# A change to a kernel

A Trainium2 kernel in Tile. Each change is traced through the code before it is run; then its result is given, and at the end why.

## The inputs

From the reference program:

~~~python
D_MODEL = 1024
BATCH = 1
SEQ = 256
DEPTH = 2
N_MIXERS = 2
N_POOL_GROUPS = 4
POOL_GROUP = D_MODEL // N_POOL_GROUPS
POOL_WINDOWS = (2, 4, 8, 16)
N_HEADS = 16
QK_NOPE = 64
QK_ROPE = 32
V_HEAD = 64
Q_LORA = D_MODEL // 4
KV_LORA = D_MODEL // 8
ROPE_THETA = 10000.0
D_FF = 11 * D_MODEL // 4
Q_BLOCK = 128
EPS = 1e-6
N_MOD = 9
N_POOL_LAYERS = (DEPTH + 1) // 2
N_MLA_LAYERS = DEPTH // 2
ATTN_SCALE = (QK_NOPE + QK_ROPE) ** -0.5
kernel_name = "hybrid_pool_mla_macaron_encoder"
_drawn_inputs = setup_inputs
def setup_inputs(seed: int = 0) -> dict:
    key = jax.random.key(seed)
    ks = jax.random.split(key, 20)
    n = jax.random.normal
    f32 = jnp.float32
    return {
        "x": n(ks[0], (BATCH, SEQ, D_MODEL), f32),
        "c": n(ks[1], (BATCH, D_MODEL), f32),
        "ada_w": n(ks[2], (DEPTH, D_MODEL, N_MOD * D_MODEL), f32) * (0.5 * D_MODEL ** -0.5),
        "ada_b": n(ks[3], (DEPTH, N_MOD * D_MODEL), f32) * 0.01,
        "norm_g": 1.0 + 0.05 * n(ks[4], (DEPTH, 6, D_MODEL), f32),
        "ffn_w_in": n(ks[5], (DEPTH, 2, D_MODEL, 2 * D_FF), f32) * D_MODEL ** -0.5,
        "ffn_w_out": n(ks[6], (DEPTH, 2, D_FF, D_MODEL), f32) * D_FF ** -0.5,
        "pool_w": n(ks[7], (N_POOL_LAYERS, N_POOL_GROUPS, POOL_GROUP, POOL_GROUP), f32) * POOL_GROUP ** -0.5,
        "pool_b": n(ks[8], (N_POOL_LAYERS, N_POOL_GROUPS, POOL_GROUP), f32) * 0.01,
        "pool_scale": 1.0 + 0.05 * n(ks[9], (N_POOL_LAYERS, D_MODEL), f32),
        "mla_w_in": n(ks[10], (N_MLA_LAYERS, D_MODEL, Q_LORA + KV_LORA + QK_ROPE), f32) * D_MODEL ** -0.5,
        "mla_q_norm": 1.0 + 0.05 * n(ks[11], (N_MLA_LAYERS, Q_LORA), f32),
        "mla_kv_norm": 1.0 + 0.05 * n(ks[12], (N_MLA_LAYERS, KV_LORA), f32),
        "mla_w_uq": n(ks[13], (N_MLA_LAYERS, Q_LORA, N_HEADS, QK_NOPE + QK_ROPE), f32) * Q_LORA ** -0.5,
        "mla_w_uk": n(ks[14], (N_MLA_LAYERS, KV_LORA, N_HEADS, QK_NOPE), f32) * KV_LORA ** -0.5,
        "mla_w_uv": n(ks[15], (N_MLA_LAYERS, KV_LORA, N_HEADS, V_HEAD), f32) * KV_LORA ** -0.5,
        "mla_w_o": n(ks[16], (N_MLA_LAYERS, N_HEADS * V_HEAD, D_MODEL), f32) * (N_HEADS * V_HEAD) ** -0.5,
    }
def setup_inputs(seed=0):
    import zlib
    import numpy as np
    out = dict(_drawn_inputs(seed))
    spreads = {}
    factors = {'pool_b': 4.215, 'mla_q_norm': 5.6}
    for name, (base, spread) in spreads.items():
        noise = np.random.default_rng([zlib.crc32(name.encode()), seed]).standard_normal(out[name].shape)
        drawn = base * np.exp(spread * noise) if base else spread * noise
        out[name] = __import__('jax').numpy.asarray(drawn.astype(out[name].dtype))
    for name, factor in factors.items():
        out[name] = (out[name] * factor).astype(out[name].dtype)
    return out
~~~

## The kernel

This version passes the check below. Parts that the changes do not touch are left out, as marked.

~~~python
import math
from contextlib import ExitStack
import numpy as np
import concourse.bass as bass
import concourse.tile as tile
from concourse import mybir
from concourse.masks import make_identity
from concourse._compat import with_exitstack
F32 = mybir.dt.float32
F32R = mybir.dt.float32r
AF = mybir.ActivationFunctionType
ALU = mybir.AluOpType
AX = mybir.AxisListType
P = 128
D = 1024
S = 256
NT = S // P
KD = D // P
# ... lines 19 to 25 left out
GW = D // NG
# ... lines 27 to 32 left out
def kernel_body(
# ... lines 34 to 36 left out
    c_in: bass.AP,
    ada_w: bass.AP,
    ada_b: bass.AP,
    norm_g: bass.AP,
# ... lines 41 to 56 left out
):
    nc = tc.nc
    PSUM = bass.MemoryType.PSUM
    cpool = ctx.enter_context(tc.tile_pool(name="const", bufs=1))
    hlp = ctx.enter_context(tc.tile_pool(name="hl", bufs=N_HL))
    rawp = ctx.enter_context(tc.tile_pool(name="raw", bufs=N_RAW))
    rowp = ctx.enter_context(tc.tile_pool(name="row", bufs=2))
    smallp = ctx.enter_context(tc.tile_pool(name="small", bufs=2))
    statp = ctx.enter_context(tc.tile_pool(name="stat", bufs=4))
    psum = ctx.enter_context(tc.tile_pool(name="psum", bufs=2, space=PSUM))
    def hl_tile(name, dt=F32R):
        return hlp.tile([P, 2048], dt, tag="hl", name=name)
    def raw_tile(name):
        return rawp.tile([P, 2048], F32, tag="raw", name=name)
    def tr_tile(name):
        return psum.tile([P, 512], F32, tag="tr", name=name)
    def acc_tile(t, name):
        return [psum.tile([P, 512], F32, tag=f"acc{t}{hf}", name=f"{name}_{hf}", bufs=1) for hf in range(2)]
    def hT_tile(t, part, name):
        return rowp.tile([P, KD, P], F32R, tag=f"hT{part}{t}", name=name, bufs=1)
    def split(h, lo, src):
        nc.scalar.copy(h, src)
        nc.vector.tensor_sub(lo, src, h.bitcast(F32))
    def mm3(ps, lh, ll, rh, rl, first, last):
        nc.tensor.matmul(ps, lhsT=lh, rhs=rh, start=first, stop=False)
        nc.tensor.matmul(ps, lhsT=lh, rhs=rl, start=False, stop=False)
        nc.tensor.matmul(ps, lhsT=ll, rhs=rh, start=False, stop=last)
    def warm(n, tag, bufs):
        scratch = psum.tile([P, 512], F32, tag=tag, name="warm", bufs=bufs)
        def more(n):
            for _ in range(n):
                nc.tensor.matmul(scratch[:, 0:P], lhsT=ident, rhs=ident, start=True, stop=True)
# ... lines 89 to 95 stand in the diff
    ident = cpool.tile([P, P], F32, name="ident")
    make_identity(nc, ident)
    ones_raw = rowp.tile([P, 512], F32, tag="hs", name="ones_raw", bufs=4)[:, 0:P]
    nc.vector.memset(ones_raw, 1.0)
    ones_r = cpool.tile([P, P], F32R, name="ones")
    nc.vector.tensor_copy(ones_r, ones_raw)
# ... lines 102 to 127 stand in the diff
                ada_b[1:2, :].rearrange("l (r p) -> (l r) p", p=P),
                mla_q_norm.rearrange("l (r p) -> (l r) p", p=P),
                mla_kv_norm.rearrange("l (r p) -> (l r) p", p=P),
            ],
            C_B + 72,
        )
    class Bulk:
        def __init__(self):
            self.tasks = []
            self.loaded = 0
            self.highs = 0
            self.done = 0
            self.fin = []
            self.after = []
        def add(self, key, load, high, low):
            self.tasks.append((key, load, high, low))
        def index(self, key):
            return next((i for i, t in enumerate(self.tasks) if t[0] == key), -1)
        def advance(self):
            while self.loaded < len(self.tasks):
                out = sum(t[3] is not None for t in self.tasks[self.done : self.loaded])
                if out >= N_RAW:
# ... lines 150 to 183 left out
        def until(self, key):
            i = self.index(key)
            while self.done <= i:
                self.step()
# ... lines 188 to 191 left out
        def finish_pe(self, n=99):
            self.after += [f() for f in self.fin[:n]]
            self.fin = self.fin[n:]
        def finish(self, n=99):
            self.finish_pe(n)
            for f in self.after:
                f()
            self.after = []
    bulk = Bulk()
    def split_work(name, st, put, width=2048):
        def high(lo_=0, hi_=width):
            if lo_ == 0:
                st.append(hl_tile(f"{name}H"))
            nc.scalar.copy(st[1][:, lo_:hi_], st[0][:, lo_:hi_])
        put_done = []
        def low(lo_=0, hi_=width, engine=nc.vector):
            if not put_done:
                st.append(hl_tile(f"{name}L"))
            raw, h, lo = st
            engine.tensor_sub(lo[:, lo_:hi_], raw[:, lo_:hi_], h[:, lo_:hi_].bitcast(F32))
            if not put_done:
                put_done.append(put(h, lo))
        return high, low
    mods = {}
    held = {}
    def ada_vector(layer, m, finish, hold=None, prefetch=None):
        st = {}
        wv = ada_w[layer].rearrange("(p k) n -> p k n", k=KD)
        def load(q):
            def go():
                if q == 1 and prefetch is not None:
                    prefetch()
                raw = raw_tile(f"ada{layer}{m}{q}")
                nc.sync.dma_start(
                    raw.rearrange("p (k n) -> p k n", k=2), wv[:, 2 * q : 2 * q + 2, m * D : (m + 1) * D]
                )
                st[q] = raw
            return go
        def compute(q):
            def go(j0=0, j1=2, n0=0, n1=D):
                rv = st[q].rearrange("p (k n) -> p k n", k=2)
                if q == 0 and j0 == 0:
                    st["acc"] = rowp.tile([P, D], F32, tag="acc", name=f"aacc{layer}{m}", bufs=3)
                acc = st["acc"]
                for j in range(j0, j1):
                    ada_step(acc[:, n0:n1], rv[:, j, n0:n1], 2 * q + j)
                if q == 3 and j1 == 2:
                    if hold is None:
                        bulk.fin += finish.parts(acc) if hasattr(finish, "parts") else [lambda: finish(acc)]
                    else:
                        held[hold] = lambda *args: finish(acc, *args)
            return go
        return [(("ada", layer, m, q), load(q), None, compute(q)) for q in range(4)]
    def ada_half(layer, m, hf, accs, pieces=(1, 1)):
        st = {}
        wv = ada_w[layer].rearrange("(p k) n -> p k n", k=KD)
        c0 = m * D + hf * 512
        def load(q):
            def go():
                raw = raw_tile(f"adah{m}{hf}{q}")
                rv = raw.rearrange("p (k n) -> p k n", k=4)
                for k in range(0, 4, 4 // pieces[q]):
                    ks = slice(k, k + 4 // pieces[q])
                    nc.sync.dma_start(rv[:, ks, :], wv[:, 4 * q + ks.start : 4 * q + ks.stop, c0 : c0 + 512])
                st[q] = raw
            return go
        def compute(q):
            def go():
                rv = st.pop(q).rearrange("p (k n) -> p k n", k=4)
                if m not in accs:
                    accs[m] = rowp.tile([P, D], F32, tag="acc", name=f"aacc{layer}{m}", bufs=3)
                acc = accs[m][:, hf * 512 : (hf + 1) * 512]
                for j in range(4):
                    ada_step(acc, rv[:, j, :], 4 * q + j)
                if q == 1:
# ... lines 267 to 272 stand in the diff
        else:
            nc.vector.scalar_tensor_tensor(acc, w, sc[:, k : k + 1], acc, op0=ALU.mult, op1=ALU.add)
    def finish_cols(layer, m, js=range(KD)):
        def go(acc, ps=None):
            ps = tr_tile(f"ps_mod{layer}{m}") if ps is None else ps
            j0, n = js[0], len(js)
            for j in js:
                nc.tensor.matmul(
                    ps[:, j : j + 1],
                    lhsT=acc[:, (j - j0) * P : (j - j0 + 1) * P],
                    rhs=ones[:, 0:1],
                    start=True,
                    stop=True,
                )
            if (layer, m) not in mods:
                mods[layer, m] = cpool.tile([P, KD], F32, name=f"mod{layer}{m}")
            col = mods[layer, m][:, j0 : j0 + n]
            b = C_B + layer * 72 + m * KD + j0
            def after():
                nc.vector.tensor_add(col, ps[:, j0 : j0 + n], cols[:, b : b + n])
                if m % 3 == 1:
                    g = (layer * 6 + 2 * (m // 3)) * KD + j0
                    nc.vector.scalar_tensor_tensor(col, col, 1.0, cols[:, g : g + n], op0=ALU.add, op1=ALU.mult)
            return after
        return go
    def finish_turned(layer, m):
        def parts(acc):
            def part(hf):
                ps = tr_tile(f"ps_turn{layer}{m}{hf}")
                for j in range(4):
                    c0 = (hf * 4 + j) * P
                    nc.tensor.transpose(ps[:, j * P : (j + 1) * P], acc[:, c0 : c0 + P], ident)
                if hf == 0:
                    mods[layer, m] = cpool.tile([P, KD], F32, name=f"mod{layer}{m}")
                col = mods[layer, m]
                def after():
                    nc.vector.reduce_sum(col[:, hf * 4 : hf * 4 + 4], ps.rearrange("p (j q) -> p j q", j=4), axis=AX.X)
                    if hf == 1:
                        b = C_B + layer * 72 + m * KD
                        nc.vector.tensor_add(col, col, cols[:, b : b + KD])
                        if m % 3 == 1:
                            g = (layer * 6 + 2 * (m // 3)) * KD
                            nc.vector.scalar_tensor_tensor(
                                col, col, 1.0, cols[:, g : g + KD], op0=ALU.add, op1=ALU.mult
                            )
                return after
# ... lines 319 to 321 left out
        finish.parts = parts
        return finish
    def shift_scale(layer, sub, held_ones=()):
        pieces = []
        for m in (3 * sub, 3 * sub + 1):
            hold = m in held_ones
            pieces += ada_vector(layer, m, (finish_cols if hold else finish_turned)(layer, m), (layer, m) if hold else None)
        return pieces
    def reduce_held(layer, m, *bank):
        return held.pop((layer, m))(*bank)
    def gate(layer, sub, hold=None, in_parts=True):
        m = 3 * sub + 2
        rows = []
        def prefetch():
            for hf in range(2):
                for ap in (
                    ada_b[layer : layer + 1, m * D + hf * 512 : m * D + (hf + 1) * 512],
                    norm_g[layer, 2 * sub + 1 : 2 * sub + 2, hf * 512 : (hf + 1) * 512],
                ):
                    r = rowp.tile([P, 512], F32, tag="bc", name="bc", bufs=4)
                    nc.sync.dma_start(r, ap.to_broadcast([P, 512]))
                    rows.append(r)
        def half(acc, dst, hf, ps, halves=None, staged=None):
            sl = slice(hf * 512, (hf + 1) * 512)
# ... lines 346 to 348 left out
            else:
                for i, part in enumerate(halves):
                    nc.tensor.matmul(ps, lhsT=ones_r, rhs=part, start=i == 0, stop=i == 1)
            if staged is not None:
                staged.append(lambda: nc.scalar.copy(dst[:, sl], ps))
            def after():
                nc.vector.tensor_add(dst[:, sl], ps if staged is None else dst[:, sl], rows[2 * hf])
                nc.vector.scalar_tensor_tensor(
                    dst[:, sl], dst[:, sl], 1.0, rows[2 * hf + 1], op0=ALU.add, op1=ALU.mult
                )
            return after
        def row_tile():
            mods[layer, m] = rowp.tile([P, D], F32, tag="G", name=f"G{layer}{sub}", bufs=1)
            return mods[layer, m]
        def finish(acc, banks, staged=None):
            dst = row_tile()
            afters = [half(acc, dst, hf, banks[hf], staged=staged) for hf in range(2)]
            def after(halves):
                for hf in halves:
                    afters[hf]()
            return after
        def parts(acc):
            st = []
            def part(hf):
                if hf == 0:
                    st.append(row_tile())
                return half(acc, st[0], hf, tr_tile(f"ps_row{layer}{m}{hf}"), splits[hf])
            splits = [None, None]
            for hf in range(2) if in_parts else ():
                pair = [rowp.tile([P, 512], F32R, tag="hs", name=f"row{x}", bufs=4) for x in "HL"]
# ... lines 379 to 381 left out
        finish.parts = parts
        return ada_vector(layer, m, finish, hold, prefetch)
    def rstd(ss, k):
        ms = statp.tile([P, 1], F32, tag="ms", name="ms")
        nc.vector.scalar_tensor_tensor(ms, ss[:, 0:1], float(k * EPS), ss[:, 1:2], op0=ALU.add, op1=ALU.add)
        r = statp.tile([P, 1], F32, tag="r", name="r")
        nc.gpsimd.tensor_tensor(r, ms, mhalf, op=ALU.pow)
        return r
    def sumsq_half(ss, src, hf, scale):
        junk = rowp.tile([P, 512], mybir.dt.bfloat16, tag="junk", name="junk", bufs=1)
        nc.scalar.activation(
            junk, src, AF.Square, scale=scale, accum_out=ss[:, hf : hf + 1]
# ... lines 394 to 396 left out
        for hf in range(2):
            sumsq_half(ss, y[hf], hf, (1.0 / 32.0) / weight)
        return ss
    def post_norm(t, y, weight, G, early=(0, 1), ss=None):
        tmp = rowp.tile([P, D], F32, tag="xr", name=f"tmp{t}")
# ... lines 402 to 404 left out
        r = rstd(ss, 1.0 / (weight * weight))
# ... lines 406 to 408 left out
    def post_add(t, y, norm, G, last=False):
        r, tmp, early = norm
        s2 = None if last else statp.tile([P, 2], F32, tag="ss", name="s2")
        for hf in range(2):
            sl = slice(hf * 512, (hf + 1) * 512)
            if hf in early:
                nc.vector.scalar_tensor_tensor(xt[t][:, sl], tmp[:, sl], r, xt[t][:, sl], op0=ALU.mult, op1=ALU.add)
            else:
                nc.vector.scalar_tensor_tensor(tmp[:, sl], y[hf], r, G[:, sl], op0=ALU.mult, op1=ALU.mult)
                nc.vector.tensor_add(xt[t][:, sl], xt[t][:, sl], tmp[:, sl])
            if last:
                nc.sync.dma_start(out[0, t * P : (t + 1) * P, sl], xt[t][:, sl])
            else:
                sumsq_half(s2, xt[t][:, sl], hf, 1.0 / 32.0)
# ... lines 423 to 425 left out
    def pre_xr(t, s2):
        return pre_scale(t, rstd(s2, 1.0))
    def pre_scale(t, r):
        xr = rowp.tile([P, D], F32, tag="xr", name=f"xr{t}")
        nc.scalar.activation(xr[:, 0:512], xt[t][:, 0:512], AF.Copy, scale=r)
        nc.vector.tensor_scalar(xr[:, 512:1024], xt[t][:, 512:1024], r, None, op0=ALU.mult)
        return xr
    def turn_half(t, hf, xr, ps=None):
        ps = tr_tile(f"ps_h{t}{hf}") if ps is None else ps
        for j in range(4):
            kk = hf * 4 + j
            nc.tensor.transpose(ps[:, j * P : (j + 1) * P], xr[:, kk * P : (kk + 1) * P], ident)
        return ps
    def mod_half(t, hf, ps, hT, layer, sub, on_act):
        A, B = mods[layer, 3 * sub + 1], mods[layer, 3 * sub]
        hh, hl = hT
        pv = ps.rearrange("p (j q) -> p j q", j=4)
        h = rowp.tile([P, 512], F32, tag="hs", name=f"hs{t}{hf}", bufs=4)
        hv = h.rearrange("p (j q) -> p j q", j=4)
        bsl = slice(hf * 4, hf * 4 + 4)
        if on_act:
            for j in range(4):
                kk = hf * 4 + j
                nc.scalar.activation(
                    hv[:, j, :], pv[:, j, :], AF.Identity, bias=B[:, kk : kk + 1], scale=A[:, kk : kk + 1]
                )
        else:
            for j in range(4):
                kk = hf * 4 + j
                nc.vector.tensor_scalar(
                    hv[:, j, :], pv[:, j, :], A[:, kk : kk + 1], B[:, kk : kk + 1], op0=ALU.mult, op1=ALU.add
                )
        def high():
            if on_act:
                nc.vector.tensor_copy(hh[:, bsl, :], hv)
            else:
                nc.scalar.copy(hh[:, bsl, :], hv)
        def low():
            nc.vector.tensor_sub(hl[:, bsl, :], hv, hh[:, bsl, :].bitcast(F32))
        return high, low, h
# ... lines 466 to 468 left out
    def pre(t, xr, layer, sub, mid=nop, banks=(None, None)):
        hT = new_hT(t)
        h0, l0, _ = mod_half(t, 0, turn_half(t, 0, xr, banks[0]), hT, layer, sub, True)
        h1, l1, _ = mod_half(t, 1, turn_half(t, 1, xr, banks[1]), hT, layer, sub, False)
# ... lines 473 to 477 left out
        return hT
    class FFN:
# ... lines 480 to 484 left out
        def load_in(self, raw, c, q):
            wi = ffn_w_in[self.layer, self.fi].rearrange("(k p) (u n) -> p k u n", p=P, u=2)
            rv = raw.rearrange("p (k u n) -> p k u n", k=4, u=2)
            for u in range(2):
                nc.sync.dma_start(rv[:, :, u, :], wi[:, 4 * q : 4 * q + 4, u, c * CW : (c + 1) * CW])
        def task_in(self, c, q):
            st = []
            def load():
                raw = raw_tile(f"wi{c}{q}")
                self.load_in(raw, c, q)
                st.append(raw)
            def put(h, lo):
                self.wi[c, q] = (h.rearrange("p (k n) -> p k n", k=4), lo.rearrange("p (k n) -> p k n", k=4))
            return (("wi", self.layer, self.fi, c, q), load, *split_work(f"wi{c}{q}", st, put))
        def task_in_whole(self, c, q):
            def load():
                raw = hl_tile(f"wi{c}{q}", F32)
                self.load_in(raw, c, q)
                self.wi[c, q] = raw.rearrange("p (k n) -> p k n", k=4)
            return (("wi", self.layer, self.fi, c, q), load, None, None)
        def task_out(self, c):
            wo = ffn_w_out[self.layer, self.fi].rearrange("(a p) d -> p a d", p=P)
            st = []
            def load():
                raw = raw_tile(f"wo{c}")
                nc.sync.dma_start(raw.rearrange("p (a d) -> p a d", a=2), wo[:, 2 * c : 2 * c + 2, :])
                st.append(raw)
            def put(h, lo):
                self.wo[c] = (h.rearrange("p (a d) -> p a d", a=2), lo.rearrange("p (a d) -> p a d", a=2))
            return (("wo", self.layer, self.fi, c), load, *split_work(f"wo{c}", st, put))
        def plan(self, ada, first_chunk=0, extra_out=None, last=NCH - 1):
            ada = list(ada)
            slots = list(range(max(2, first_chunk - 1), last))
            per = {c: len(ada) * (i + 1) // len(slots) - len(ada) * i // len(slots) for i, c in enumerate(slots)}
            seq = []
            take = lambda n: [ada.pop(0) for _ in range(min(n, len(ada)))]
            if extra_out is not None:
                seq += [self.task_out(extra_out)]
            for c in range(first_chunk, NCH):
                if c == 2:
                    seq += [self.task_out(1)]
                seq += [self.task_in(c, 0), self.task_in(c, 1)]
# ... lines 527 to 534 left out
        def need_in(self, c, q):
            bulk.until(("wi", self.layer, self.fi, c, q))
        def high_in(self, c, q):
            bulk.high(("wi", self.layer, self.fi, c, q))
        def high_out(self, c):
            bulk.high(("wo", self.layer, self.fi, c))
        def need_out(self, c):
            bulk.until(("wo", self.layer, self.fi, c))
        def mm_in(self, ps, c, t, hT, ks):
            hh, hl = hT
            for k in ks:
                wh, wl = self.wi[c, k // 4]
                mm3(ps, hh[:, k, :], hl[:, k, :], wh[:, k % 4, :], wl[:, k % 4, :], k == 0, k == KD - 1)
        def act(self, ps, c, t):
            sil = smallp.tile([P, CW], F32, tag="sil", name=f"sil{c}{t}")
            nc.scalar.activation(sil, ps[:, 0:CW], AF.Silu)
# ... lines 551 to 553 left out
        def inn(self, c, t, hT, mid=nop):
            ps = psum.tile([P, 512], F32, tag="in", name=f"in{c}{t}")
            self.mm_in(ps, c, t, hT, range(4))
            mid()
            self.mm_in(ps, c, t, hT, range(4, KD))
# ... lines 559 to 568 left out
        def outt(self, c, t, mid=nop):
# ... lines 570 to 574 left out
            parts = [
# ... lines 576 to 619 left out
        def head_first(self, hT, h0, halves):
# ... lines 621 to 691 left out
        def body(self, c0, hT, c1=NCH - 2):
# ... lines 693 to 695 left out
        def tail(self, hT, post0, pre0, after, next_weights, nxt=None, between=nop, between2=(nop, nop), silu_done=nop):
# ... lines 697 to 718 left out
            xr = after(s2)
# ... lines 720 to 730 left out
    def pool_task():
        st = []
        def load():
            raw = raw_tile("pw")
            nc.sync.dma_start(
                raw.rearrange("p (k n) -> p k n", n=GW), pool_w[0].rearrange("g (a p) n -> p (g a) n", p=P)
            )
            st.append(raw)
# ... lines 739 to 753 left out
        for hf in range(2):
# ... lines 755 to 767 left out
        for hf in range(2):
# ... lines 769 to 789 left out
        for hf in halves:
# ... lines 791 to 794 left out
    def mla_tasks():
        wv = mla_w_in.rearrange("(k p) n -> p k n", p=P)
        n_in = 4 * WIN_COLS
        def add(key, fill, width, put):
            st = []
            def load():
                raw = raw_tile(key)
                fill(raw)
                st.append(raw)
            bulk.add((key,), load, *split_work(key, st, put, width))
        for q in range(2):
            add(
                f"mwi{q}",
                lambda raw, q=q: nc.sync.dma_start(
                    raw[:, :n_in].rearrange("p (k n) -> p k n", k=4), wv[:, 4 * q : 4 * q + 4, :]
# ... lines 810 to 819 left out
        def fill_ukv(raw):
            nc.sync.dma_start(raw[:, 0:1024], mla_w_uk)
            nc.sync.dma_start(raw[:, 1024:2048], mla_w_uv)
        add("mukv", fill_ukv, 2048, lambda h, lo: mla.__setitem__("ukv", (h, lo)))
        for q in range(2):
            add(
                f"muq{q}",
                lambda raw, q=q: nc.sync.dma_start(raw, mla_w_uq[q * P : (q + 1) * P, :]),
# ... lines 828 to 831 left out
        for q in range(4):
            add(
                f"mwo{q}",
                lambda raw, q=q: nc.sync.dma_start(
                    raw.rearrange("p (j d) -> p j d", j=2), wov[:, 2 * q : 2 * q + 2, :]
# ... lines 837 to 842 left out
    def mla_consts():
        mla["ktab"] = cpool.tile([P, NT, 64], F32, name="ktabs")
# ... lines 845 to 849 left out
    def mla_latents(t, hT, mid=nop):
        hh, hl = hT
        ps = psum.tile([P, 512], F32, tag="in", name=f"lat{t}")
        for k in range(KD):
# ... lines 854 to 856 left out
            mm3(ps[:, :WIN_COLS], hh[:, k, :], hl[:, k, :], wh[:, k % 4, :], wl[:, k % 4, :], k == 0, k == KD - 1)
        return ps
    def mla_latents_sq(t, ps):
        junk = rowp.tile([P, 512], mybir.dt.bfloat16, tag="junk", name="junk", bufs=1)
        ss = statp.tile([P, 2], F32, tag="ss", name="ss")
        nc.scalar.activation(junk[:, :QL], ps[:, :QL], AF.Square, scale=QL**-0.5, accum_out=ss[:, 0:1])
        nc.scalar.activation(junk[:, :KVL], ps[:, QL : QL + KVL], AF.Square, scale=KVL**-0.5, accum_out=ss[:, 1:2])
        cn = rowp.tile([P, 512], F32, tag="hs", name=f"cn{t}", bufs=4)
        kr = statp.tile([P, 64], F32, tag="kr", name="kr", bufs=2)
# ... lines 866 to 872 left out
    def mla_latents_norm(t, ps, ss, cn):
# ... lines 874 to 877 left out
        def scale():
            nc.vector.tensor_scalar(cn[:, :QL], ps[:, :QL], r[:, 0:1], None, op0=ALU.mult)
            nc.scalar.activation(cn[:, QL : QL + KVL], ps[:, QL : QL + KVL], AF.Copy, scale=r[:, 1:2])
        return scale
    def mla_latT(t, cn):
        if t == 0:
            lats = [rowp.tile([P, D], F32R, tag="acc", name=f"latT{i}", bufs=3) for i in range(2)]
            mla["latT"] = lats
        lq, lk = mla["latT"]
        ts = slice(t * P, (t + 1) * P)
# ... lines 888 to 891 left out
        pt = tr_tile(f"ps_lat{t}")
        for j in (2, 3, 0, 1):
            nc.tensor.transpose(pt[:, j * P : (j + 1) * P], cn[:, j * P : (j + 1) * P], ident)
        cs = rowp.tile([P, 512], F32, tag="hs", name=f"cs{t}", bufs=4)
        nc.vector.tensor_mul(
            cs[:, : 3 * P].rearrange("p (j q) -> p j q", j=3),
            pt[:, : 3 * P].rearrange("p (j q) -> p j q", j=3),
            cols[:, C_Q : C_Q + 3].unsqueeze(2).to_broadcast([P, 3, P]),
# ... lines 900 to 904 left out
    def mla_values(t):
        ckh, ckl = mla["ck"]
        uh, ul = mla["ukv"]
        ts = slice(t * P, (t + 1) * P)
        v = rowp.tile([P, D], F32, tag=f"hTH{t}", name=f"v{t}", bufs=1)
# ... lines 910 to 912 left out
        for hf in range(2):
            sl = slice(hf * 512, (hf + 1) * 512)
            wsl = slice(1024 + hf * 512, 1024 + (hf + 1) * 512)
# ... lines 916 to 918 left out
            copies.append(lambda put=put, sl=sl, ps=ps: put(v[:, sl], ps))
# ... lines 920 to 923 left out
    def mla_heads(during_act, during):
# ... lines 925 to 927 left out
        kt = [
            rowp.tile([P, KD, P], F32R, tag=f"hTL{s}", name=f"kT{s}", bufs=1)
# ... lines 930 to 933 left out
        def rotary_keys(s):
            for x, kr_x in enumerate(mla["kr"]):
                nc.vector.tensor_copy(kt[s][64:128, 0, x, :], kr_x[64:128, :].bitcast(F32))
                nc.scalar.copy(kt[s][0:64, 1, x, :], kr_x[0:64, :].bitcast(F32))
        oTh = hl_tile("oTH").rearrange("p (j q) -> p j q", j=KD)
        oTl = hl_tile("oTL").rearrange("p (j q) -> p j q", j=KD)
        mla["o"] = (oTh, oTl)
        accs = {}
        st = {}
        LATE = HEADS - 3
        def att(i, h):
            if i not in accs:
                accs[i] = acc_tile(i, f"att{i}")
            return accs[i][h % 2]
        def pe_k(h):
            pr = h // 2
            ps = tr_tile(f"ps_k{pr}")
            wsl = slice(pr * P, (pr + 1) * P)
            mm3(ps[:, :S], uh[:, wsl], ul[:, wsl], ckh, ckl, True, True)
            st["k", pr] = ps
        def k_high(h):
            pr, s = h // 2, (h // 2) % 2
            for o in range(2):
                b = slice(o * 64, o * 64 + 64)
                nc.scalar.copy(kt[s][b, o, 0, :], st["k", pr][b, :S])
        def k_low(h):
            pr, s = h // 2, (h // 2) % 2
            ps = st.pop(("k", pr))
            for o in range(2):
                b = slice(o * 64, o * 64 + 64)
                nc.vector.tensor_sub(kt[s][b, o, 1, :], ps[b, :S], kt[s][b, o, 0, :].bitcast(F32))
        def pe_q(h):
            ps = tr_tile(f"ps_q{h}")
            wsl = slice(h * P, (h + 1) * P)
# ... lines 968 to 975 left out
        def q_high(h):
            qh = smallp.tile([P, S], F32R, tag="gH", name=f"qh{h}", bufs=3)
            nc.scalar.copy(qh, st["q", h])
            st["qh", h] = qh
        def q_low(h):
            ql = smallp.tile([P, S], F32R, tag="gL", name=f"ql{h}", bufs=3)
            nc.vector.tensor_sub(ql, st["q", h], st["qh", h].bitcast(F32))
            st["q", h] = (st.pop(("qh", h)), ql)
        def pe_s(h):
            s = (h // 2) % 2
            qh, ql = st.pop(("q", h))
            ps = psum.tile([P, 512], F32, tag="in", name=f"s{h}")
            for t in range(NT):
                ts = slice(t * P, (t + 1) * P)
# ... lines 990 to 998 left out
        def s_exp(h):
            ps, nm = st.pop(("s", h)), st.pop(("nm", h))
            p = rowp.tile([P, 512], F32, tag="hs", name=f"p{h}", bufs=4)
# ... lines 1002 to 1015 left out
        def pe_pt(h):
            p = st.pop(("p", h))
            ps = att(0, h) if h < LATE else tr_tile(f"pt{h}")
            pv = ps.rearrange("p (k q) -> p k q", k=2)
            for kk in range(2):
                for t in range(NT):
                    nc.tensor.transpose(
                        pv[:, kk, t * P : (t + 1) * P], p[:, t * S + kk * P : t * S + (kk + 1) * P], ident
                    )
            st["pt", h] = ps
        def pt_copy(h):
            if h % 2 == 0:
                st["pT", h // 2] = rowp.tile([P, 2, 2, S], F32, tag="xr", name=f"pT{h // 2}")
            nc.scalar.copy(st["pT", h // 2][:, h % 2], st.pop(("pt", h)).rearrange("p (k q) -> p k q", k=2))
        def pe_pv(h):
            pr = h // 2
            pT = st.pop(("pT", pr))
            ps = (att(1, pr) if h < LATE + 1 else psum.tile([P, 512], F32, tag="in", name=f"pv{h}"))[:, 0:S]
# ... lines 1034 to 1045 left out
        def o_low(h):
            nc.vector.tensor_sub(oTl[:, h // 2, :], st.pop(("o", h // 2)), oTh[:, h // 2, :].bitcast(F32))
# ... lines 1048 to 1067 left out
            on(i, 5, odd(pe_pv))
            on(i, 2, s_exp)
            on(i, 6, odd(o_low))
            during(i)
            on(i, 0, q_high)
            on(i, 0, even(k_low))
    def mla_out(t, acc, js):
        oTh, oTl = mla["o"]
        ts = slice(t * P, (t + 1) * P)
        for j in js:
            wh, wl = mla["wo", j // 2]
            for lhs, rhs, f, l in (
                (oTh, wh, j == 0, False),
                (oTh, wl, False, False),
                (oTl, wh, False, j == KD - 1),
            ):
                for hf in range(2):
                    nc.tensor.matmul(
                        acc[hf],
                        lhsT=lhs[:, j, ts],
                        rhs=rhs[:, j % 2, hf * 512 : (hf + 1) * 512],
                        start=f,
                        stop=l,
# ... lines 1091 to 1102 stand in the diff
    for t_ in first:
        bulk.add(*t_)
    ss2 = shift_scale(0, 2, (6, 7))
    f0.plan(ss1[4:] + gate(0, 0, in_parts=False) + ss2[:4] + gate(0, 1, hold="pool") + ss2[4:6], first_chunk=4, extra_out=2)
    pool_task()
    for t_ in ss2[6:]:
        bulk.add(*t_)
    f2.plan(gate(0, 2) + shift_scale(1, 0) + shift_scale(1, 1))
    f3.plan(gate(1, 0) + shift_scale(1, 2, (6, 7)) + gate(1, 1, hold="mla"))
    mla_tasks()
    f5.plan(gate(1, 2), last=NCH - 3)
    def first_rstd(t):
        s2 = statp.tile([P, 2], F32, tag="ss", name="s2")
        for hf in range(2):
            sumsq_half(s2, xt[t][:, hf * 512 : (hf + 1) * 512], hf, 1.0 / 32.0)
        return s2
    def chain1_of(y, weight, G, layer, sub, ss=None):
        def gen():
            r = post_norm(1, y, weight, G, ss=ss)
            yield
            s2 = post_add(1, y, r, G)
            yield
            xr = pre_xr(1, s2)
            yield
            yield pre(1, xr, layer, sub, banks=acc_tile(1, "ps_h1"))
        return gen
    def ffn(f, hT0, chain1, layer, sub, nlayer, nsub, next_weights, nxt=None, silu_done=nop):
        hT1 = f.head(hT0, chain1)
        f.body(2, [hT0, hT1])
        return ffn_tail(f, [hT0, hT1], layer, sub, nlayer, nsub, next_weights, nxt, silu_done=silu_done)
    def ffn_tail(f, hT, layer, sub, nlayer, nsub, next_weights, nxt=None, between=nop, between2=(nop, nop), silu_done=nop):
        G = lambda: mods[layer, 3 * sub + 2]
        return f.tail(
            hT,
            lambda acc: post(0, acc, 0.5, G()),
            lambda xr: pre(0, xr, nlayer, nsub),
            lambda s2: pre_xr(0, s2),
            next_weights,
            nxt,
            between,
# ... lines 1143 to 1191 stand in the diff
    f0.body(4, hT, 5)
    turn_late()
    f0.body(5, hT)
    def to_pool():
        bulk.until(("pw",))
    ada2, ada3 = ("ada", 0, 7, 2), ("ada", 0, 7, 3)
    def last_ada2():
        pool_consts()
        bulk.low_part(ada2, 1, 2, True, 512, D)
    hT0 = ffn_tail(
        f0, hT, 0, 0, 0, 1, to_pool,
        between=lambda: bulk.low_part(ada2, 0, 1, False),
        between2=(lambda: bulk.low_part(ada2, 1, 2, False, 0, 512), last_ada2),
    )
    acc1 = f0.acc[1]
    z0 = pool_map(0, hT0)
    r = post_norm(1, acc1, 0.5, mods[0, 2])
    for dst, src in z0:
        nc.scalar.copy(dst, src)
    s2 = post_add(1, acc1, r, mods[0, 2])
    rows_of_gate = held["pool"]([psum.tile([P, 512], F32, tag="in", name=f"ps_row{hf}") for hf in range(2)])
    rows_of_gate([0])
    accp0 = pool_bias(0)
    pool_mix(accp0, 0, 0)
    xr = pre_xr(1, s2)
    rows_of_gate([1])
    bulk.low_part(ada3, 0, 1, False)
    f2.high_in(0, 0)
    hT1 = pre(1, xr, 0, 1)
# ... lines 1221 to 1223 left out
    f2.high_in(0, 1)
# ... lines 1225 to 1227 left out
    f2.high_in(1, 0)
# ... lines 1229 to 1232 left out
    more = warm(0, "in", 2)
    after = [reduce_held(0, 6)]
    more(2)
    after += [reduce_held(0, 7)]
    more(6)
    y0 = pool_scale_rows(0, accp0)
    r = post_norm(0, y0, 1.0, mods[0, 5], (0,))
    s2 = post_add(0, y0, r, mods[0, 5])
    y1 = pool_scale_rows(1, accp1, (0,))
    xr = pre_xr(0, s2)
    pool_scale_rows(1, accp1, (1,))
    ss = post_sq(y1, 1.0)
    for f in after:
        f()
    hT0 = pre(0, xr, 0, 2)
# ... lines 1248 to 1250 left out
    hT0 = ffn(f2, hT0, chain1_of(y1, 1.0, mods[0, 5], 0, 2, ss), 0, 2, 1, 0, next_f3, ("wi", 1, 0, 1, 0))
    def next_mla():
        bulk.until(("mwi1",))
        mla_consts()
    hT0 = ffn(f3, hT0, chain1_of(f2.acc[1], 0.5, mods[0, 8], 1, 0), 1, 0, 1, 1, next_mla, silu_done=lambda: preload(AF.Exp))
    acc1 = f3.acc[1]
    lat0 = mla_latents(0, hT0)
    after = [reduce_held(1, 7, psum.tile([P, 512], F32, tag="acc00", name="ps_mod17", bufs=1))]
    mla_query_consts()
    r = post_norm(1, acc1, 0.5, mods[1, 2])
    bulk.high(("mukv",))
    s2 = post_add(1, acc1, r, mods[1, 2])
    bulk.low_part(("mukv",), 1024, 2048, False)
    xr = pre_xr(1, s2)
    ss0, cn0 = mla_latents_sq(0, lat0)
    scale0 = mla_latents_norm(0, lat0, ss0, cn0)
    hT1 = pre(1, xr, 1, 1)
# ... lines 1268 to 1276 left out
    after += [reduce_held(1, 6, psum.tile([P, 512], F32, tag="acc01", name="ps_mod16", bufs=1))]
    for f in after:
        f()
    warm(2, "acc10", 1)
# ... lines 1281 to 1284 left out
    more = warm(0, "in", 2)
# ... lines 1286 to 1300 left out
    def during(i):
        if i == 1:
            out_acc["v"] = mla_values(1)
        elif i == 2:
            for f in out_acc.pop("v"):
# ... lines 1306 to 1311 left out
        elif i == HEADS + 2:
            out_acc[0] = acc_tile(0, "accm0")
            mla_out(0, out_acc[0], range(0, 4))
            bulk.until(("mwo2",))
            rows_of_gate([0])
        elif i == HEADS + 3:
            bulk.until(("mwo3",))
            rows_of_gate([1])
            f5.high_in(0, 0)
        elif i == HEADS + 5:
            mla_out(0, out_acc[0], range(4, 7))
            preload(AF.Silu)
# ... lines 1324 to 1327 left out
    r = post_norm(0, acc0, 1.0, mods[1, 5])
    s2 = post_add(0, acc0, r, mods[1, 5])
    acc1 = acc_tile(1, "accm1")
    mla_out(1, acc1, range(0, 6))
    f5.high_in(0, 1)
    xr = pre_xr(0, s2)
    f5.need_in(0, 1)
    f5.high_in(1, 0)
    hT0 = pre(0, xr, 1, 2)
    mla_out(1, acc1, range(6, 8))
    hT1 = f5.head(hT0, chain1_of(acc1, 1.0, mods[1, 5], 1, 2))
    f5.body(2, [hT0, hT1])
    f5.tail([hT0, hT1], lambda acc: post(0, acc, 0.5, mods[1, 8], True), nop, nop, nop)
    post(1, f5.acc[1], 0.5, mods[1, 8], True)
def _shape_constants():
    f = np.float32
    t = np.arange(S)
    mix = np.zeros((S, NG, S), f)
    for g, w in enumerate((2, 4, 8, 16)):
# ... lines 1347 to 1356 left out
    scale = f(96.0**-0.5)
    qtab = np.stack([np.concatenate([one, rope]), np.concatenate([rope, one])], axis=1) * scale
# ... lines 1359 to 1363 left out
_INS = [
    "x", "c", "ada_w", "ada_b", "norm_g", "ffn_w_in", "ffn_w_out", "pool_w", "pool_b", "pool_scale",
# ... lines 1366 to 1368 left out
def kernel(**inputs):
# ... lines 1370 to 1382 left out
    host["mla_w_uk"] = host["mla_w_uk"][0].reshape(KVL, D)
    host["mla_w_uv"] = host["mla_w_uv"][0].reshape(KVL, D)
# ... lines 1385 to 1387 left out
    for name in _INS:
        a = np.ascontiguousarray(host[name])
        arrays[f"in_{name}_dram"] = a
        args.append(
            nc.dram_tensor(f"in_{name}_dram", a.shape, mybir.dt.from_np(a.dtype), kind="ExternalInput").ap()
        )
    args.append(nc.dram_tensor("out_0_dram", (1, S, D), F32, kind="ExternalOutput").ap())
# ... lines 1395 to 1398 left out
~~~

## The check

Each version is built for the chip and then run in the instruction-level simulator with its race detector on. The run must end, and the outputs must be finite and agree with the reference within bounds. A version can fail by a data race, a semaphore race, a deadlock, NaN or inf, wrong values, a read of memory that it has not written, or a refusal by the build. The simulator fills memory that was never written with NaN and refuses most reads of bytes that still belong to an earlier tile. Tile gives a tile its slot at its first write; tiles of one tag take their slots in the order in which the code first writes them, while other ready work may be reordered; a deadlock over slots is found when the kernel is built.

## Change 1, to the kernel above

~~~diff
--- before.py
+++ after.py
@@ -89,7 +89,7 @@
         more(n)
         return more
     c_col = cpool.tile([P, KD], F32, name="c_col")
-    nc.sync.dma_start(c_col, c_in.rearrange("o (p k) -> p (o k)", k=KD))
+    nc.scalar.dma_start(c_col, c_in.rearrange("o (p k) -> p (o k)", k=KD))
     xt = [rowp.tile([P, D], F32, tag=f"x{t}", name=f"x{t}", bufs=1) for t in range(NT)]
     def load_x(t):
         nc.sync.dma_start(xt[t], x_in[0, t * P : (t + 1) * P, :])
@@ -102,26 +102,28 @@
     ones = ones_r.bitcast(F32)
     mhalf = cpool.tile([P, 1], F32, name="mhalf")
     nc.vector.memset(mhalf, -0.5)
+    zeros = cpool.tile([P, 4], F32, name="zeros")
+    nc.vector.memset(zeros, 0.0)
     sc = cpool.tile([P, KD], F32, name="sc")
-    nc.scalar.activation(sc, c_col, AF.Silu)
     cols = cpool.tile([P, 96 + 144 + 3], F32, name="cols")
     C_B = 96
     C_Q = 96 + 144
     C_KV = C_Q + 2
-    def load_columns(parts, base):
+    def load_columns(parts, base, queue=nc.sync):
         rows = rowp.tile([P, 512], F32, tag="bc", name="rows", bufs=4)[:, :P]
         n = 0
         for ap in parts:
             r = ap.shape[0]
-            nc.sync.dma_start(rows[n : n + r, :], ap)
+            queue.dma_start(rows[n : n + r, :], ap)
             n += r
         def turn():
             ps = tr_tile("ps_cols")
             nc.tensor.transpose(ps[:, :n], rows[:n, :], ident[:n, :n])
             nc.vector.tensor_copy(cols[:, base : base + n], ps[:, :n])
         return turn
-    turn_g = load_columns([norm_g.rearrange("l m (j p) -> (l m j) p", p=P)], 0)
-    turn_b = load_columns([ada_b[0:1, :].rearrange("l (r p) -> (l r) p", p=P)], C_B)
+    turn_g = load_columns([norm_g.rearrange("l m (j p) -> (l m j) p", p=P)], 0, nc.scalar)
+    turn_b = load_columns([ada_b[0:1, :].rearrange("l (r p) -> (l r) p", p=P)], C_B, nc.scalar)
+    nc.scalar.activation(sc, c_col, AF.Silu)
     def load_columns_late():
         return load_columns(
             [
@@ -267,6 +269,44 @@
                     bulk.fin.append(lambda: finish_cols(layer, m, range(hf * 4, hf * 4 + 4))(acc))
             return go
         return [(("adah", m, hf, q), load(q), None, compute(q)) for q in range(2)]
+    def ada_half_pe(layer, m, pieces):
+        wv = ada_w[layer].rearrange("(p k) n -> p k n", k=KD)
+        c0 = m * D
+        st = {}
+        def load(q):
+            def go():
+                raw = raw_tile(f"adah{m}0{q}")
+                rv = raw.rearrange("p (k n) -> p k n", k=4)
+                for k in range(0, 4, 4 // pieces):
+                    ks = slice(k, k + 4 // pieces)
+                    nc.sync.dma_start(rv[:, ks, :], wv[:, 4 * q + ks.start : 4 * q + ks.stop, c0 : c0 + 512])
+                st[q] = rv
+            return go
+        def compute(q):
+            def go():
+                if q == 0:
+                    st["ps"] = tr_tile(f"ps_sum{m}")
+                    nc.tensor.matmul(st["ps"][:, 0:4], lhsT=ident, rhs=zeros, start=True, stop=False, skip_group_check=True)
+                ps, rv = st["ps"], st.pop(q)
+                for k in range(4):
+                    for j in range(4):
+                        nc.tensor.matmul(
+                            ps[:, j : j + 1],
+                            lhsT=rv[:, k, j * P : (j + 1) * P],
+                            rhs=sc[:, 4 * q + k : 4 * q + k + 1],
+                            start=False,
+                            stop=False,
+                            skip_group_check=True,
+                        )
+                if q == 1:
+                    nc.tensor.matmul(ps[:, 0:4], lhsT=ident, rhs=zeros, start=False, stop=True, skip_group_check=True)
+                    mods[layer, m] = cpool.tile([P, KD], F32, name=f"mod{layer}{m}")
+                    b = C_B + layer * 72 + m * KD
+                    bulk.after.append(
+                        lambda: nc.vector.tensor_add(mods[layer, m][:, 0:4], ps[:, 0:4], cols[:, b : b + 4])
+                    )
+            return go
+        return [(("adah", m, 0, q), load(q), None, compute(q)) for q in range(2)]
     def ada_step(acc, w, k):
         if k == 0:
             nc.vector.tensor_scalar(acc, w, sc[:, 0:1], None, op0=ALU.mult)
@@ -1091,12 +1131,12 @@
                     )
     f0, f2, f3, f5 = FFN(0, 0), FFN(0, 1), FFN(1, 0), FFN(1, 1)
     accs = {}
-    first = ada_half(0, 0, 0, accs) + ada_half(0, 1, 0, accs, (1, 2))
+    first = ada_half_pe(0, 0, 2) + ada_half(0, 1, 0, accs, (2, 2))
     with_load = lambda t, f: (t[0], lambda: (t[1](), f()), *t[2:])
     first[1] = with_load(first[1], lambda: load_x(0))
-    first[2] = with_load(first[2], lambda: load_x(1))
+    first[3] = with_load(first[3], lambda: load_x(1))
     h01, h11 = ada_half(0, 0, 1, accs), ada_half(0, 1, 1, accs, (1, 2))
-    first += [f0.task_in_whole(0, 0), h01[0], f0.task_in(1, 0), h01[1], *h11, f0.task_in_whole(2, 0)]
+    first += [f0.task_in_whole(0, 0), f0.task_in(1, 0), *h01, h11[0], f0.task_in_whole(2, 0), h11[1]]
     ss1 = shift_scale(0, 1)
     first += [f0.task_in(0, 1), ss1[0], f0.task_in(1, 1), ss1[1], f0.task_in(2, 1), f0.task_out(0)]
     first += [ss1[2], f0.task_out(1), ss1[3], f0.task_in(3, 0), f0.task_in(3, 1)]
@@ -1143,49 +1183,57 @@
             between2,
             silu_done,
         )
-    bulk.until(("adah", 0, 0, 1))
     turn_g()
     turn_b()
-    bulk.finish_pe()
+    bulk.until(("adah", 0, 0, 1))
     s20 = first_rstd(0)
-    xr0 = pre_xr(0, s20)
     bulk.until(("adah", 1, 0, 0))
+    r0 = rstd(s20, 1.0)
     bulk.finish()
-    s21 = first_rstd(1)
-    xr1 = pre_xr(1, s21)
+    xr0 = rowp.tile([P, D], F32, tag="xr", name="xr0")
+    for hf in range(2):
+        nc.scalar.activation(xr0[:, hf * 512 : (hf + 1) * 512], xt[0][:, hf * 512 : (hf + 1) * 512], AF.Copy, scale=r0)
     hT = [new_hT(0), new_hT(1)]
     turned = [turn_half(0, 0, xr0)]
-    warm(6, "acc11", 1)
-    turned += [turn_half(1, 0, xr1, psum.tile([P, 512], F32, tag="acc10", name="ps_h10", bufs=1))]
-    warm(4, "acc11", 1)
+    scratch = psum.tile([P, 512], F32, tag="acc11", name="warm", bufs=1)
+    for _ in range(4):
+        nc.tensor.matmul(scratch, lhsT=ident, rhs=xt[0][:, 0:512], start=True, stop=True)
     bulk.until(("adah", 1, 0, 1))
+    s21 = first_rstd(1)
     bulk.finish()
-    parts = [mod_half(t, 0, ps, hT[t], 0, 0, t == 1) for t, ps in enumerate(turned)]
+    parts = [mod_half(0, 0, turned[0], hT[0], 0, 0, False)]
+    h_first = [parts[0][2]]
+    xr1 = pre_xr(1, s21)
     def first_halves():
-        bulk.until(("adah", 0, 1, 0))
+        ps = turn_half(1, 0, xr1, psum.tile([P, 512], F32, tag="acc10", name="ps_h10", bufs=1))
+        parts.append(mod_half(1, 0, ps, hT[1], 0, 0, True))
+        h_first.append(parts[1][2])
         yield
         for high, low, _ in parts:
             high()
             low()
+        f0.high_in(1, 0)
         bulk.until(("wi", 0, 0, 1, 0))
+        bulk.until(("adah", 0, 1, 0))
         yield
         bulk.until(("adah", 0, 1, 1))
         bulk.finish()
         late = [turn_half(0, 1, xr0)]
         yield
+        bulk.until(("adah", 1, 1, 0))
+        late += [turn_half(1, 1, xr1)]
         yield
         bulk.until(("adah", 1, 1, 1))
         f0.high_in(0, 1)
+        yield
         bulk.finish()
-        late += [turn_half(1, 1, xr1)]
         late = [mod_half(t, 1, ps, hT[t], 0, 0, t == 0) for t, ps in enumerate(late)]
         for high, _, _ in late:
             high()
         for _, low, _ in late:
             low()
         yield
-        yield
-    f0.head_first(hT, [p[2] for p in parts], first_halves())
+    f0.head_first(hT, h_first, first_halves())
     turn_late = load_columns_late()
     f0.unit(3, 0, hT[0])
     f0.unit(3, 1, hT[1])
~~~

### Trace

1. Hunks in diff order.
- `c_col` load moves from `nc.sync` to `nc.scalar`.
- New const tile `zeros` [128,4], memset on VectorE. The `Silu` writing `sc` moves below the column loads. `load_columns` gains `queue`; g and b go on `nc.scalar`.
- New `ada_half_pe`: PSUM tile of tag `tr` (`ps_sum0`), PE sums, `mods[0,0]`, a `bulk.after` entry.
- `first` is rebuilt with `ada_half_pe(0, 0, 2)` and other pieces; `load_x(1)` moves to `first[3]`; the order after it changes to `*h01, h11[0], task_in_whole(2,0), h11[1]`.
- Start-up: `turn_g`/`turn_b` first, `rstd` split out, `xr0` scaled wholly on ScalarE, `warm` replaced by four matmuls into `acc11`.
- `first_halves`: the row tile 1 transposes move. `turn_half(1, 1, xr1)` now runs before `bulk.until(("adah", 1, 1, 1))` and the last `bulk.finish()`. `h_first` is filled during the generator.

2. Scalar-queue loads. `nc.scalar.dma_start(c_col, ...)` is a plain F32 copy, legal on that queue: the Trainium skill's DMA page makes ACT-issued DMAs HWDGE and reserves casts and accumulates for GpSimd. `nc.scalar.activation(sc, c_col, AF.Silu)` reads `c_col` after its load under the same name, and Tile supplies the wait. The parameter default `queue=nc.sync` keeps `load_columns_late()` unchanged. Closed.

3. `zeros` is read only by the two bracketing matmuls and is written by `nc.vector.memset(zeros, 0.0)` before them. `ident` and `zeros` are both F32 in SBUF: lhsT [128,128], rhs [128,4], output [128,4]. Legal.

4. Is the PE sum the right number? `wv` is `"(p k) n -> p k n"` with k=8, and `c_col` is `"o (p k) -> p (o k)"`, so row p*8+k of the weights meets `sc[p,k]`. At q=0, k=0, j=0 the matmul contracts p of `rv[:,0,0:128]` with `sc[:,0:1]` into column 0. A middle trip, q=0, k=3, j=2, uses `rv[:,3,256:384]` and `sc[:,3:4]`, into column 2. The last, q=1, k=3, j=3, uses `sc[:,7:8]` into column 3. Column j, partition r is therefore output j*128+r, the layout that `cols[:, b : b + 4]` has. m=0 needs no gain since 0 % 3 is not 1. Correct.

5. Do the accumulation bits hold? The opening matmul has `start=True` on columns 0:4 of all four quadrants. It clears the bank's bits, writes zeros and sets the bits of those columns. All 32 following matmuls use `start=False`, so each adds, and the closing one adds zero. The bank belongs to this `tr` tile alone, so no other group clears its bits. This is the PSUM page's `first_mm` rule. `skip_group_check` is a builder argument whose definition is not printed; it is not used as evidence.

6. `accs[0]` is no longer created in `first[0:2]`. `if m not in accs` creates it in `h01`, and `finish_cols` gets the half slice 512:1024. `mods[0,0]` already exists from `ada_half_pe`, so `if (layer, m) not in mods` skips creation and columns 4:8 are written. The `acc` tag has three slots and holds `accs[1]`, then `accs[0]`. Closed.

7. `xr0` is F32 [128,1024] of tag `xr` (2 slots), both halves written by the loop. `xr1` takes the other slot. `scratch` matmuls read `xt[0][:, 0:512]`, loaded with `first[1]`; their output is 512 F32, one bank, with no reader. Closed.

8. The `tr` slots. `psum` has `bufs=2`, and `tr_tile` gives no override, so two banks serve the tag. The others are `acc00, acc01, acc10, acc11` at one each and `in` at two: 2+4+2 = 8, so PSUM is full. First writes early on:
- `ps_cols` (g) s0, `ps_cols` (b) s1; each read by its `tensor_copy`.
- `ps_sum0` s0; read by the `tensor_add` at the first `bulk.finish()`.
- `turned[0]` s1; read by `mod_half(0, 0, ...)`.
- `ps_mod01`, first half, s0, at the second `bulk.finish()`; read by its `after`.
`mod_half(0,0)` needs `mods[0,0]` and `mods[0,1]` columns 0:4, which are written without waiting for `turned[0]`'s slot. No cycle. `turn_half(1, 0)` passes bank `acc10`, so it takes no `tr` slot.

9. The later half, in `first_halves`. `bulk.until(("adah", 0, 1, 1))` then `bulk.finish()`: `finish_cols(0, 0, range(4, 8))` takes a `tr` tile, read at once by its `after`. `late = [turn_half(0, 1, xr0)]` takes a second one, X. After `adah 1,1,0`, `late += [turn_half(1, 1, xr1)]` takes a third, Y; the slot of the mod tile is free by then. X and Y are now live in both slots.

10. Who frees X and Y? Their only printed readers are `mod_half(t, 1, ps, hT[t], 0, 0, t == 0)`, written after the last `bulk.finish()`. For X it is `nc.scalar.activation(hv[:, j, :], pv[:, j, :], AF.Identity, bias=B[:, kk : kk + 1], scale=A[:, kk : kk + 1])` with kk = 4..7. `A` is `mods[0, 1]`. Y's reader, `nc.vector.tensor_scalar`, takes the same columns.

11. Who writes `mods[0,1]` columns 4:8? The task `("adah", 1, 1, 1)` appends `lambda: finish_cols(layer, m, range(hf * 4, hf * 4 + 4))(acc)` to `bulk.fin`. It runs in the last `bulk.finish()` with `ps=None`, so `ps = tr_tile(...)`, a fourth tile Z. Z's matmuls need a slot; its `after` adds `ps[:, 4:8]` into `mods[0,1][:, 4:8]`.

12. Does Z find a slot? Z needs X or Y released. X and Y are released after `mod_half` reads them. Both reads need `A[:, 4:8]`, which is written from Z. The cycle is Z's first write → release of X or Y → `mod_half` → `mods[0,1]` 4:8 → Z. The dependence is on the actual columns, so no finer tracking removes it. Reordering cannot help, since tiles of one tag are first written in code order and Y precedes Z.

13. Was this there before? The old text had `bulk.finish()` and only then `late += [turn_half(1, 1, xr1)]`: X in one slot, Z in the other, Z read by its `after`, then Y took Z's slot. The swap makes the cycle.

14. Could left-out code defuse it? `head_first` and `Bulk.step` are not printed. The generator's own order is fixed: Y's `turn_half` comes before the printed `until` of `adah 1,1,1` and the following finish. Only an unseen step of that task with an unseen finish, both before Y, would avoid it; nothing printed shows one.

15. Weighing. The arithmetic, bits and operands of the PE sum hold. The slot cycle over the two `tr` banks does not depend on timing, and such a cycle is found when the kernel is built, before any value is compared. The forecast is a deadlock over the `tr` slots, at the last `bulk.finish()` of `first_halves`.

Verdict before the run: it deadlocks (chance of passing: 7 in 100).

### Result

The version deadlocked.

~~~text
DeadlockException: Deadlock detected!
Tile ps_mod01_346 (needed by I-347, InstMatmult from kernel.py::320) is waiting for a slot of tag 'tr' of pool 'psum' (bufs=2); all of that tag's slots are held by ps_h01_299, ps_h11_323.
Tile wi21_369 (needed by I-370, InstDMACopy from kernel.py::529) is waiting for a slot of tag 'raw' of pool 'raw' (bufs=4); all of that tag's slots are held by ada030_291, ada031_338, wi01_270, wi11_320.
If the tiles on a line above must be live at the same time, raise bufs= for their tag or give some of them another tag.
  line 1443, in kernel: with _tile.TileContext(nc) as tc, tc.manual_schedule():
~~~

## Trying a fix

Step 12 found this cycle: ps_mod01_346 is its Z, and ps_h01_299 and ps_h11_323 are its X and Y in the two `tr` slots. The `raw` line, wi21_369, likely follows from the stall. The repair can write Y after the last `bulk.finish()`; no other bank is shown free.

~~~diff
--- before.py
+++ after.py
@@ -1222,5 +1222,4 @@
         yield
         bulk.until(("adah", 1, 1, 0))
-        late += [turn_half(1, 1, xr1)]
         yield
         bulk.until(("adah", 1, 1, 1))
@@ -1228,4 +1227,5 @@
         yield
         bulk.finish()
+        late += [turn_half(1, 1, xr1)]
         late = [mod_half(t, 1, ps, hT[t], 0, 0, t == 0) for t, ps in enumerate(late)]
         for high, _, _ in late:
~~~

`ps_mod01` can now take the slot beside `ps_h01`, its `after` reads it, and only then does `ps_h11` need that slot, as in the kernel before the change. No tile, bank or byte is added. The risks are a separate `raw` cycle behind wi21 and the left-out `head_first`, which may use the second halves before the sixth step of the generator writes them. Both look less likely than a pass. Chance of passing: 80 in 100.

The patched version passed the check.

The pass confirms that the slot cycle is gone, that the `raw` wait ended with it, and that the left-out `head_first` accepts the second halves as late as they come; the patched version was not run on a chip. The patch cures the fault. It gives up transposing `xr1` ahead of the last sums. A bank of another tag for `ps_h11`, as `ps_h10` has with `acc10`, would keep that, if left-out lines leave one free.

## Why change 1 failed

The rule, from the stated slot behaviour, is that a tile takes its slot at its first write and tiles of one tag are first written in code order. A tile may therefore not wait for a slot whose release needs that tile's own data. Before the change, `bulk.finish()` stood above the transposes of row tile 1, so the column sums had been written and read before a second transposed half took a slot.

On a chip. The build stops while the instructions are being ordered, so no program exists and nothing reaches a chip.

The trace in hindsight. Step 12 decided it, on steps 8 to 11, which hold.

Recounted: `tr` has 2 banks, the four `acc` tags have 1 each and `in` has 2, so 8 in all; 2 × 4 × 4 = 32 column matmuls lie between the two bracketing ones.

Step 14 rested on left-out lines (`head_first`, `Bulk.step`) and said so; the first result settles that nothing there defused the cycle. Steps 4 and 5 on the PE sum could not be tested by that run, because the build stopped; the patched version keeps `ada_half_pe` and passed, which agrees with them.

To carry over. When a change adds a tile to a tag or changes the order of first writes within it, list the tiles of that tag that are live at each first write. If they fill every slot, check that at least one of them can be released without data that comes from the waiting tile and without work that is held up behind that tile's first write.
